# Router top-k stage: per-tile logit hand-off, selection mask and softmax preparation

A Trainium2 kernel in raw Bass, reviewed for correctness before it was run.

## The reference

~~~python
import jax, jax.numpy as jnp
from jax import lax
import numpy as np
D_MODEL = 1024
BATCH = 1
SEQ = 256
DEPTH = 1
DEC_BATCH = 8
DEC_SEQ = 8
PAST_LEN = 2048
PAGE_SIZE = 128
LRU_WIDTH = D_MODEL
LRU_HEADS = 16
LRU_BLOCK = LRU_WIDTH // LRU_HEADS
LRU_C = 8.0
CONV_A_WIDTH = 4
SC_WIDTH = D_MODEL
CONV_B_WIDTH = 3
IN_WIDTH = 2 * LRU_WIDTH + 3 * SC_WIDTH + 2 * D_MODEL
N_EXPERTS = 32
TOP_K = 4
D_FF = D_MODEL
SWIGLU_LIMIT = 7.0
SWIGLU_ALPHA = 1.702
MOE_BLOCK = 128
LN_EPS = 1e-5
DEEPNORM_ALPHA = (2.0 * DEPTH) ** 0.25
DEEPNORM_BETA = (8.0 * DEPTH) ** -0.25
kernel_name = "hawk_shortconv_moe_deepnorm_step"
def layernorm(x, g, b):
    xf = x.astype(jnp.float32)
    mu = jnp.mean(xf, axis=-1, keepdims=True)
    var = jnp.mean(jnp.square(xf - mu), axis=-1, keepdims=True)
    y = (xf - mu) * lax.rsqrt(var + LN_EPS) * g.astype(jnp.float32) + b.astype(jnp.float32)
    return y.astype(x.dtype)
def causal_dwconv(x, buf, w):
    width = w.shape[0]
    s = x.shape[1]
    xp = jnp.concatenate([buf.astype(x.dtype), x], axis=1)
    y = xp[:, 0:s] * w[0]
    for k in range(1, width):
        y = y + xp[:, k:k + s] * w[k]
    return y, xp[:, -(width - 1):]
def rglru(x, wa, ba, wx, bx, lam, h0):
    bsz, s, _ = x.shape
    xb = x.reshape(bsz, s, LRU_HEADS, LRU_BLOCK)
    r = jax.nn.sigmoid((jnp.einsum("bshi,hij->bshj", xb, wa).reshape(bsz, s, LRU_WIDTH) + ba).astype(jnp.float32))
    i = jax.nn.sigmoid((jnp.einsum("bshi,hij->bshj", xb, wx).reshape(bsz, s, LRU_WIDTH) + bx).astype(jnp.float32))
    log_a = -LRU_C * r * jax.nn.softplus(-lam.astype(jnp.float32))
    a = jnp.exp(log_a)
    b = jnp.sqrt(-jnp.expm1(2.0 * log_a)) * (i * x.astype(jnp.float32))
    b = b.at[:, 0].add(a[:, 0] * h0.astype(jnp.float32))
    def combine(left, right):
        a_l, b_l = left
        a_r, b_r = right
        return a_l * a_r, a_r * b_l + b_r
    _, h = lax.associative_scan(combine, (a, b), axis=1)
    return h.astype(x.dtype), h[:, -1].astype(x.dtype)
def moe_ffn(x, router_w, router_b, w_gu, b_gu, w_down, b_down):
    bsz, s, d = x.shape
    t = bsz * s
    x2 = x.reshape(t, d)
    logits = x2.astype(jnp.float32) @ router_w.astype(jnp.float32) + router_b.astype(jnp.float32)
    top_vals, top_idx = lax.top_k(logits, TOP_K)
    gates = jax.nn.softmax(top_vals, axis=-1).astype(x.dtype)
    n_assign = t * TOP_K
    flat_e = top_idx.reshape(n_assign).astype(jnp.int32)
    flat_tok = jnp.repeat(jnp.arange(t, dtype=jnp.int32), TOP_K)
    flat_w = gates.reshape(n_assign)
    order = jnp.argsort(flat_e)
    sorted_e = flat_e[order]
    counts = jnp.zeros((N_EXPERTS,), jnp.int32).at[flat_e].add(1)
    padded = (counts + MOE_BLOCK - 1) // MOE_BLOCK * MOE_BLOCK
    start = jnp.cumsum(counts) - counts
    end_pad = jnp.cumsum(padded)
    start_pad = end_pad - padded
    dest = start_pad[sorted_e] + jnp.arange(n_assign, dtype=jnp.int32) - start[sorted_e]
    n_blocks = -(-n_assign // MOE_BLOCK) + N_EXPERTS
    n_rows = n_blocks * MOE_BLOCK
    row_tok = jnp.full((n_rows,), t, jnp.int32).at[dest].set(flat_tok[order])
    row_w = jnp.zeros((n_rows,), x.dtype).at[dest].set(flat_w[order])
    block_e = jnp.minimum(
        jnp.searchsorted(end_pad, jnp.arange(n_blocks, dtype=jnp.int32) * MOE_BLOCK, side="right"),
        N_EXPERTS - 1)
    x_rows = jnp.concatenate([x2, jnp.zeros((1, d), x.dtype)], axis=0)[row_tok]
    x_rows = x_rows.reshape(n_blocks, MOE_BLOCK, d)
    def expert_block(args):
        xb, e = args
        gu = xb @ w_gu[e] + b_gu[e]
        gate = jnp.minimum(gu[:, :D_FF], SWIGLU_LIMIT)
        up = jnp.clip(gu[:, D_FF:], -SWIGLU_LIMIT, SWIGLU_LIMIT)
        h = (up + 1.0) * (gate * jax.nn.sigmoid(SWIGLU_ALPHA * gate))
        return h @ w_down[e] + b_down[e]
    y_rows = lax.map(expert_block, (x_rows, block_e)).reshape(n_rows, d)
    y = jax.ops.segment_sum(y_rows * row_w[:, None], row_tok, num_segments=t + 1)[:t]
    return y.reshape(bsz, s, d)
def hybrid_layer(x, h0, conv_a_buf, sc_buf, w_in, b_in, conv_a_w, conv_a_b, lru_wa, lru_ba, lru_wx, lru_bx,
                 lru_lambda, conv_b_w, w_out, ln1_g, ln1_b, router_w, router_b, w_gu, b_gu, w_down, b_down,
                 ln2_g, ln2_b):
    proj = x @ w_in + b_in
    splits = [LRU_WIDTH, 2 * LRU_WIDTH, 2 * LRU_WIDTH + SC_WIDTH, 2 * LRU_WIDTH + 2 * SC_WIDTH,
              2 * LRU_WIDTH + 3 * SC_WIDTH, 2 * LRU_WIDTH + 3 * SC_WIDTH + D_MODEL]
    xa, ga, b_gate, c_gate, v_sc, m_a, m_b = jnp.split(proj, splits, axis=-1)
    xa_c, conv_a_new = causal_dwconv(xa, conv_a_buf, conv_a_w)
    h, h_last = rglru(xa_c + conv_a_b, lru_wa, lru_ba, lru_wx, lru_bx, lru_lambda, h0)
    y_a = h * jax.nn.gelu(ga)
    u_c, sc_new = causal_dwconv(c_gate * v_sc, sc_buf, conv_b_w)
    y_b = b_gate * u_c
    mixed = (jax.nn.sigmoid(m_a) * y_a + jax.nn.sigmoid(m_b) * y_b) @ w_out
    x = layernorm(DEEPNORM_ALPHA * x + mixed, ln1_g, ln1_b)
    x = layernorm(DEEPNORM_ALPHA * x + moe_ffn(x, router_w, router_b, w_gu, b_gu, w_down, b_down), ln2_g, ln2_b)
    return x, h_last, conv_a_new, sc_new
def setup_inputs(seed: int = 0) -> dict:
    key = jax.random.key(seed)
    ks = jax.random.split(key, 26)
    nrm = lambda k, shape, scale: scale * jax.random.normal(k, shape, jnp.float32)
    u = jax.random.uniform(ks[9], (DEPTH, LRU_WIDTH), jnp.float32, 0.9, 0.999)
    a0 = u ** (1.0 / LRU_C)
    lru_lambda = jnp.log(a0) - jnp.log1p(-a0)
    return {
        "x_prompt": nrm(ks[0], (BATCH, SEQ, D_MODEL), 1.0),
        "x_sample": nrm(ks[1], (DEC_BATCH, DEC_SEQ, D_MODEL), 1.0),
        "state_rglru_h": nrm(ks[2], (DEPTH, DEC_BATCH, LRU_WIDTH), 0.5),
        "state_rglru_conv": nrm(ks[3], (DEPTH, DEC_BATCH, CONV_A_WIDTH - 1, LRU_WIDTH), 1.0),
        "state_shortconv": nrm(ks[4], (DEPTH, DEC_BATCH, CONV_B_WIDTH - 1, SC_WIDTH), 1.0),
        "w_in": nrm(ks[5], (DEPTH, D_MODEL, IN_WIDTH), D_MODEL ** -0.5),
        "b_in": nrm(ks[6], (DEPTH, IN_WIDTH), 0.02),
        "conv_a_w": nrm(ks[7], (DEPTH, CONV_A_WIDTH, LRU_WIDTH), CONV_A_WIDTH ** -0.5),
        "conv_a_b": nrm(ks[8], (DEPTH, LRU_WIDTH), 0.02),
        "lru_wa": nrm(ks[10], (DEPTH, LRU_HEADS, LRU_BLOCK, LRU_BLOCK), LRU_BLOCK ** -0.5),
        "lru_ba": nrm(ks[11], (DEPTH, LRU_WIDTH), 0.02),
        "lru_wx": nrm(ks[12], (DEPTH, LRU_HEADS, LRU_BLOCK, LRU_BLOCK), LRU_BLOCK ** -0.5),
        "lru_bx": nrm(ks[13], (DEPTH, LRU_WIDTH), 0.02),
        "lru_lambda": lru_lambda,
        "conv_b_w": nrm(ks[14], (DEPTH, CONV_B_WIDTH, SC_WIDTH), CONV_B_WIDTH ** -0.5),
        "w_out": nrm(ks[15], (DEPTH, D_MODEL, D_MODEL), DEEPNORM_BETA * D_MODEL ** -0.5),
        "ln1_g": 1.0 + nrm(ks[16], (DEPTH, D_MODEL), 0.02),
        "ln1_b": nrm(ks[17], (DEPTH, D_MODEL), 0.02),
        "router_w": nrm(ks[18], (DEPTH, D_MODEL, N_EXPERTS), D_MODEL ** -0.5),
        "router_b": nrm(ks[19], (DEPTH, N_EXPERTS), 0.01),
        "w_gu": nrm(ks[20], (DEPTH, N_EXPERTS, D_MODEL, 2 * D_FF), D_MODEL ** -0.5),
        "b_gu": nrm(ks[21], (DEPTH, N_EXPERTS, 2 * D_FF), 0.02),
        "w_down": nrm(ks[22], (DEPTH, N_EXPERTS, D_FF, D_MODEL), DEEPNORM_BETA * D_FF ** -0.5),
        "b_down": nrm(ks[23], (DEPTH, N_EXPERTS, D_MODEL), 0.02),
        "ln2_g": 1.0 + nrm(ks[24], (DEPTH, D_MODEL), 0.02),
        "ln2_b": nrm(ks[25], (DEPTH, D_MODEL), 0.02),
    }
def reference(x_prompt, x_sample, state_rglru_h, state_rglru_conv, state_shortconv, w_in, b_in, conv_a_w,
              conv_a_b, lru_wa, lru_ba, lru_wx, lru_bx, lru_lambda, conv_b_w, w_out, ln1_g, ln1_b, router_w,
              router_b, w_gu, b_gu, w_down, b_down, ln2_g, ln2_b):
    xp, xs = x_prompt, x_sample
    bp = x_prompt.shape[0]
    hp_l, cp_l, sp_l, hs_l, cs_l, ss_l = [], [], [], [], [], []
    for l in range(DEPTH):
        params = (w_in[l], b_in[l], conv_a_w[l], conv_a_b[l], lru_wa[l], lru_ba[l], lru_wx[l], lru_bx[l],
                  lru_lambda[l], conv_b_w[l], w_out[l], ln1_g[l], ln1_b[l], router_w[l], router_b[l],
                  w_gu[l], b_gu[l], w_down[l], b_down[l], ln2_g[l], ln2_b[l])
        h0 = jnp.zeros((bp, LRU_WIDTH), xp.dtype)
        ca0 = jnp.zeros((bp, CONV_A_WIDTH - 1, LRU_WIDTH), xp.dtype)
        cb0 = jnp.zeros((bp, CONV_B_WIDTH - 1, SC_WIDTH), xp.dtype)
        xp, hp, cp, sp = hybrid_layer(xp, h0, ca0, cb0, *params)
        xs, hs, cs, ss = hybrid_layer(xs, state_rglru_h[l], state_rglru_conv[l], state_shortconv[l], *params)
        hp_l.append(hp); cp_l.append(cp); sp_l.append(sp)
        hs_l.append(hs); cs_l.append(cs); ss_l.append(ss)
    return (xp, xs, jnp.stack(hp_l), jnp.stack(cp_l), jnp.stack(sp_l), jnp.stack(hs_l), jnp.stack(cs_l),
            jnp.stack(ss_l))
_drawn_inputs = setup_inputs
def setup_inputs(seed=0):
    import zlib
    import numpy as np
    out = dict(_drawn_inputs(seed))
    spreads = {}
    factors = {'lru_ba': 8.0,
     'lru_bx': 7.129,
     'router_b': 3.084,
     'b_gu': 8.0,
     'b_down': 6.379,
     'ln2_g': 2.85,
     'ln2_b': 2.807}
    for name, (base, spread) in spreads.items():
        noise = np.random.default_rng([zlib.crc32(name.encode()), seed]).standard_normal(out[name].shape)
        drawn = base * np.exp(spread * noise) if base else spread * noise
        out[name] = __import__('jax').numpy.asarray(drawn.astype(out[name].dtype))
    for name, factor in factors.items():
        out[name] = (out[name] * factor).astype(out[name].dtype)
    return out
~~~

## The kernel before

This version produced NaN or inf:

~~~text
NonfiniteError: x_tok_55 has 2048 nonfinite elements, 16.666666666666664%
~~~

Parts that the change does not touch are left out, as marked.

~~~python
from contextlib import ExitStack
import concourse.bass as bass
from concourse import mybir
P = 128
D = 1024
KC = D // P
SEQ, DB, DS = 256, 8, 8
NS = DB * DS
T = SEQ + NS
TILES = [(0, P), (P, P), (2 * P, NS)]
IN_W = 7 * D
NP = 7 * KC
RING = 4
PB = 4
SLOTS, UNITS = 10, 6
WIDE = 4 * D
LOOP = 14
ALONE = (0, LOOP, LOOP + 2)
AHEAD = 3
NE, TOPK, FF = 32, 4, 1024
ROWS = 64
MAX_EXTRA = T * TOPK // ROWS
NB = (T + ROWS - 1) // ROWS
HALF = 512
ALPHA = 2.0 ** 0.25
EPS = 1e-5
LIMIT, SW_ALPHA = 7.0, 1.702
XA, GA, BG, CG, V, MA, MB = range(7)
ORDER = [XA, CG, V, GA, BG, MA, MB]
CAW, CAB, LBA, LBX, LAM, CBW, BIN = 0, 32, 40, 48, 56, 64, 88
NPRM = BIN + 7 * KC
ALU = mybir.AluOpType
ACT = mybir.ActivationFunctionType
AX_X = mybir.AxisListType.X
# ... lines 35 to 39 left out
XB, TB, CB = 2, 3, (4, 6, 4)
LAST_SUMS = ((1, 6), (0, 4), (2, 0))
T_ORDER = (2, 0, 1)
XT_BANK = {2: 5, 0: 0, 1: 2}
PREV, LIST = LOOP - 1, 24
LOWEST, HIGHEST = -3.0e38, 3.0e38
# ... lines 46 to 52 left out
def hybrid_layer(nc, x_prompt, x_sample, state_h, state_conv, state_sc, w_in, b_in, conv_a_w,
# ... lines 54 to 58 left out
    with ctx:
        def sb(name, shape, dt=F32):
            return ctx.enter_context(nc.sbuf_tensor(name, shape, dt))
        def sem(name):
            return ctx.enter_context(nc.semaphore(name))
        base = -(-nc.sbuf_base // 32) * 32
        size = (nc.sbuf_usable_end - base) // 32 * 32
        ctx.enter_context(nc.sbuf_tensor("arena", [P, size // 4], F32))
        slot = 4 * WIDE
        XT, X1 = SLOTS * slot, SLOTS * slot + 12 * D
        MID = X1 + 12 * D
        MID_SIZE = 10 * D
# ... lines 71 to 136 left out
        PS = ctx.enter_context(nc.psum_tensor("PS", [P, 8, HALF], F32))
# ... lines 138 to 166 left out
        def route(n):
            rat[0] += n
            assert rat[0] <= D
            return x_tok[:, 2, rat[0] - n:rat[0]]
        lg = route(120).rearrange("p (t e) -> p t e", t=3)
        left = route(120).rearrange("p (t e) -> p t e", t=3)
        route(96)
        mask = place("mask", [P, 3, NE], XT + 8 * D + 4 * (rat[0] - 96), F32R)
        mask_f = mask[:, :, :].bitcast(F32)
        ext, incl, excl = (route(32) for _ in range(3))
        top = route(24).rearrange("p (t k) -> p t k", t=3)
        ek = route(96).rearrange("p (t e) -> p t e", t=3)
        es = route(3)
        tab = route(64).rearrange("p (a e) -> p a e", a=2)
# ... lines 181 to 203 left out
        var_ok, std_ok, x1_ok = sem("var_ok"), sem("std_ok"), sem("x1_ok")
        x1_turned, x1T_ok, lg_done, lg_taken = (sem(n) for n in ("x1_turned", "x1T_ok", "lg_done", "lg_taken"))
        top_ok, exp_ok = sem("top_ok"), sem("exp_ok")
        mask_ok, rank_done, gate_ok = sem("mask_ok"), sem("rank_done"), sem("gate_ok")
        consts_r, cnt_done = sem("consts_r"), sem("cnt_done")
        pos_ok, pos_turned, posT_ok = sem("pos_ok"), sem("pos_turned"), sem("posT_ok")
# ... lines 210 to 232 left out
        def _(sp):
# ... lines 234 to 238 left out
            def rows_of_unit(n, e):
                u, e = n % UNITS, ds(n // UNITS, 1) if e is None else ds(e, 1)
                if u < 4:
                    return 2, w_gu[0, e, 2 * u * P:2 * (u + 1) * P, :].rearrange("a (p j) n -> p (a j) n", j=2)
                u -= 4
                return 4, w_down[0, e, 4 * u * P:4 * (u + 1) * P, :].rearrange("a (p j) n -> p (a j) n", j=4)
            def load_unit(n, e=None):
                k, src = rows_of_unit(n, e)
                sp.dma_start(ring[:, n % SLOTS, :].rearrange("p (j n) -> p j n", j=k), src)\
                  .then_inc(unit_in[n % SLOTS], 16)
            def load_half(n, j):
                sp.dma_start(ring[:, n, j * 2 * D:(j + 1) * 2 * D], rows_of_unit(n, None)[1][:, j, :])\
                  .then_inc(unit_in[n], 16)
            load_piece(0)
            sp.dma_start(x_tok[:, 0:2, :], x_prompt[0].rearrange("(t p) d -> p t d", p=P)).then_inc(x_in, 16)
            sp.dma_start(x_tok[0:NS, 2, :], x_sample.rearrange("b s d -> (b s) d")).then_inc(x_in, 16)
            load_piece(1)
            rows = 0
# ... lines 257 to 266 left out
            sp.wait_ge(zero_ok, 1)
            for a, w in enumerate((lru_wa, lru_wx)):
                for j in range(2):
                    sp.dma_start(wab[64 * j:64 * j + 64, a, :, 64 * j:64 * j + 64],
# ... lines 271 to 285 left out
            sp.dma_start(rw[:, :, :], router_w[0].rearrange("(k p) e -> p k e", p=P)).then_inc(misc_in, 16)
            sp.dma_start(rb[:, :], router_b[0:1, :].to_broadcast([P, NE])).then_inc(misc_in, 16)
            sp.dma_start(ln_g, ln1_g[0:1, :].to_broadcast([P, D])).then_inc(ln_in, 16)
            for j in range(4):
                if j < 2:
# ... lines 291 to 295 left out
            load_unit(4)
            sp.dma_start(ln_b, ln1_b[0:1, :].to_broadcast([P, D])).then_inc(ln_in, 16)
            load_unit(6)
            sp.wait_ge(block_ok, KC + 1)
# ... lines 300 to 324 left out
            sp.wait_ge(used, n_more * (2 * UNITS) + (UNITS * NE - SLOTS + 1))
            sp.dma_start(ln2g, ln2_g[0:1, :].to_broadcast([P, D])).then_inc(ln2_in, 16)
            sp.dma_start(ln2b, ln2_b[0:1, :].to_broadcast([P, D])).then_inc(ln2_in, 16)
            for q, (t, _) in enumerate(LAST_SUMS):
                t0, n = TILES[t]
                if q < 2:
                    sp.wait_ge(out_ok, q + 1)
# ... lines 332 to 337 left out
        def _(pool):
# ... lines 339 to 342 left out
            pool.affine_select(out=ident[:, :], in_=ident[:, :], compare_op=ALU.not_equal, fill=1.0,
                               base=0, pattern=[[-1, P]], channel_multiplier=1).then_inc(const_ok, 1)
            pool.affine_select(out=upper[:, :], in_=upper[:, :], compare_op=ALU.is_gt, fill=0.0,
                               base=0, pattern=[[1, P]], channel_multiplier=-1).then_inc(const_ok, 1)
            pool.memset(wab, 0.0).then_inc(zero_ok, 1)
            pool.iota(iota, pattern=[[1, ROWS]], base=1, channel_multiplier=0,
                      allow_small_or_imprecise_dtypes=True).then_inc(const_ok, 1)
            pool.iota(row_no[:, :], pattern=[[0, 1]], base=0, channel_multiplier=1,
                      allow_small_or_imprecise_dtypes=True).then_inc(const_ok, 1)
            for q, (t, _) in enumerate(LAST_SUMS[:2]):
                n = TILES[t][1]
                pool.wait_ge(scaled_ok, q + 1)
                pool.tensor_tensor(x1[0:n, t, :], x1[0:n, t, :], ln2g[0:n, :], ALU.mult).then_inc(pool_own, 1)
# ... lines 356 to 358 left out
        def _(act):
# ... lines 360 to 393 left out
                    act.activation(xa_s[:, :, 3:11], sm(ps), ACT.Identity, bias=bias).then_inc(proj_taken, 1)
                elif m in (CG, V, BG):
                    if m == CG:
                        act.wait_ge(block_ok, c + 1)
                    act.activation({CG: cgt, V: vt, BG: bgt}[m], ps, ACT.Identity, bias=bias).then_inc(proj_taken, 1)
                elif m == GA:
                    act.activation(gel, ps, ACT.Gelu_apprx_tanh, bias=bias).then_inc(proj_taken, 1)
                else:
                    dst, o = (tma, c) if m == MA else (tmb, KC + c)
                    act.activation(dst, ps, ACT.Tanh, bias=bhalf[:, o:o + 1], scale=0.5).then_inc(proj_taken, 1)
                if j == 6:
                    act.wait_ge(gates_done, 2 * c + 2)
                    act.activation(ti, PS[:, 7, 0:T], ACT.Tanh, bias=ghalf[:, KC + c:KC + c + 1], scale=0.5)\
                       .then_inc(gates_taken, 1)
                    act.activation(tr, PS[:, 6, 0:T], ACT.Tanh, bias=ghalf[:, c:c + 1], scale=0.5)\
                       .then_inc(gates_taken, 1)
                    act.wait_ge(gates_taken, 2 * c + 4)
                    act.activation(tr, tr, ACT.Tanh, bias=sp2[:, c:c + 1], scale=sp2[:, c:c + 1]).then_inc(t_ok, 1)
                    act.wait_ge(t_ok, c + 1)
                    act.activation(sq, tr, ACT.Sqrt).then_inc(sq_ok, 1)
            def turned(q):
                t0, n = TILES[T_ORDER[q]]
                act.wait_ge(x1_turned, q + 1)
                b = XT_BANK[T_ORDER[q]]
                if n == P:
                    src = PS[:, b:b + 2, :].rearrange("p a (k m) -> p (a k) m", m=P)
                else:
                    src = PS[:, b, :].rearrange("p (k m) -> p k m", m=n)
                act.activation(xT[:, :, t0:t0 + n], src, ACT.Copy).then_inc(x1T_ok, 1)
            act.wait_ge(wout_done, 1)
            act.activation(x1[0:NS, 2, HALF:D], PS[64:64 + NS, 4, :], ACT.Copy).then_inc(shifted, 1)
            for q, t in enumerate(T_ORDER):
                n = TILES[t][1]
                act.wait_ge(var_ok, q + 1)
                act.activation(mv[0:n, t, 3:4], mv[0:n, t, 2:3], ACT.Sqrt).then_inc(std_ok, 1)
                if q == 1:
                    turned(0)
            turned(1)
            act.wait_ge(so_turned, 1)
            act.activation(so_rows.rearrange("r (a n) -> r a n", a=2), PS[0:54, 6:8, :], ACT.Copy)\
               .then_inc(so_ok, 1)
            turned(2)
            act.wait_ge(so_ok, 1)
            row = 0
            for dst, n in ((h_prompt[0], 1), (h_sample[0], 8), (conv_prompt[0, 0], 3),
                           (conv_sample[0].rearrange("b j d -> (b j) d"), 24), (sc_prompt[0, 0], 2),
                           (sc_sample[0].rearrange("b j d -> (b j) d"), 16)):
                act.dma_start(dst, so_rows[row:row + n, :]).then_inc(so_out, 16)
                row += n
            act.wait_ge(top_ok, 1)
            act.activation(ek, ek, ACT.Exp).then_inc(exp_ok, 1)
            def take_xg(count):
                act.wait_ge(xg_done, count)
                act.activation(xg_sb, PS[:, XB, :], ACT.Copy).then_inc(xg_ok, 1)
            def take_xgT(count):
                act.wait_ge(tx_done, count)
                act.activation(xgT_f, PS[:, TB, :], ACT.Copy).then_inc(xgT_ok, 1)
            take_xg(1)
            take_xgT(1)
            act.wait_ge(pos_turned, 1)
            act.activation(posT4[:, :], PS[:, 6, 0:T], ACT.Copy).then_inc(posT_ok, 1)
            act.wait_ge(gate_turned, 1)
            act.activation(gT_hi[:, :], PS[:, 7, 0:T], ACT.Copy).then_inc(gT_ok, 1)
            def one_expert(i, it):
                act.wait_ge(gm_ok, 2 * it + (i + 1))
                act.activation(th, gm, ACT.Tanh, scale=SW_ALPHA / 2).then_inc(th_ok, 1)
                if i + 1 < NE:
                    take_xg(2 * it + (rows_in(i) + 1))
                act.wait_ge(ht_done, 2 * it + (i + 1))
                act.activation(hT_f, PS[:, TB, :], ACT.Copy, scale=0.5).then_inc(hT_ok, 1)
                if i + 1 < NE:
                    take_xgT(2 * it + (rows_in(i) + 1))
                act.wait_ge(used, 2 * UNITS * it + UNITS * (i + 1))
                for a in range(2):
                    act.activation(y_rows(a, 0), PS[64 * a:64 * a + 64, XB, :], ACT.Copy).then_inc(yhi_ok, 1)
            for i in range(LOOP):
                one_expert(i, 0)
            act.wait_ge(items_ok, 1)
            n_loop = act.value_load(pairs[0:1, 0:1], min_val=1, max_val=1 + MAX_EXTRA // 2)
            n_more = act.value_load(pairs[0:1, 1:2], min_val=0, max_val=MAX_EXTRA // 2)
            with act.Fori(0, n_loop) as it:
                for i in range(LOOP, LOOP + 2):
                    one_expert(i, it)
            take_xg(2 * n_more + rows_in(LOOP + 2))
            take_xgT(2 * n_more + rows_in(LOOP + 2))
            for i in range(LOOP + 2, NE):
                one_expert(i, n_more)
            for q, (t, bank) in enumerate(LAST_SUMS):
                n = TILES[t][1]
                act.wait_ge(var_ok, q + 4)
                act.activation(mv[0:n, t, 3:4], mv[0:n, t, 2:3], ACT.Sqrt).then_inc(std_ok, 1)
                if q < 2:
                    act.wait_ge(spread_ok, q + 1)
                    act.activation(x1[0:n, t, :], y_acc[0:n, t, :], ACT.Identity, bias=mv[0:n, t, 6:7],
                                   scale=mv[0:n, t, 4:5])\
                       .then_inc(scaled_ok, 1)
            act.wait_ge(so_out, 96)
        @block.tensor
        def _(pe):
# ... lines 493 to 500 left out
            for k in range(KC):
                if k >= 6:
                    pe.wait_ge(proj_taken, k - 5)
                    pe.wait_ge(xlo_ok, k - 5)
                for t, (t0, n) in enumerate(TILES):
                    last = pe.transpose(PS[:, k % 6, t0:t0 + n], x_tok[0:n, t, k * P:(k + 1) * P], ident[0:n, 0:n])
                last.then_inc(x_turned, 1)
# ... lines 508 to 515 left out
            with pe.Fori(0, KC // PB) as g:
                for q in range(7 * PB):
# ... lines 518 to 520 left out
                    for k in range(KC):
                        if q == 0 and k == KC - 1:
                            pe.wait_ge(xlo_ok, KC)
                        for n, (w, x) in enumerate(((w_hi, x_hi), (w_hi, x_lo), (w_lo, x_hi))):
                            last = mm(PS[:, j % 6, 0:T], w[:, q % RING, k, :], x[:, k, :],
                                      start=(k == 0 and n == 0), stop=(k == KC - 1 and n == 2))
# ... lines 527 to 531 left out
                        for a in range(2):
                            mm(PS[:, 6 + a, 0:T], wcur[:, a, :], xc, start=True, stop=True).then_inc(gates_done, 1)
            pe.wait_ge(proj_taken, KC + 7 * KC)
            def project(t, a, ks):
                t0, n = TILES[t]
                out = PS[64 * a:64 * a + n, 4, :] if t == 2 else PS[0:n, 2 * t + a, :]
                for k in ks:
                    last = mm(out, mixT[:, k, t0:t0 + n], slot_out[:, k // 2, k % 2, a * HALF:(a + 1) * HALF],
                              start=(k == 0), stop=(k == KC - 1))
                return last
            for k in range(KC - 1):
                pe.wait_ge(block_ok, k + 2)
                pe.wait_ge(wout_in[k // 2], 16)
                for a in range(2):
                    project(2, a, [k])
            project(0, 0, range(KC - 1))
            pe.wait_ge(block_ok, KC + 1)
            for a in range(2):
                last = project(2, a, [KC - 1])
            last.then_inc(wout_done, 1)
            project(0, 0, [KC - 1]).then_inc(wout_done, 1)
            for t, a in ((0, 1), (1, 0), (1, 1)):
                project(t, a, range(KC)).then_inc(wout_done, 1)
            def turn_x1(q):
                n = TILES[T_ORDER[q]][1]
                pe.wait_ge(x1_ok, q + 1)
                for k in range(KC):
                    b = XT_BANK[T_ORDER[q]] + (k * n) // HALF
                    o = (k * n) % HALF
                    last = pe.transpose(PS[:, b, o:o + n], x1[0:n, T_ORDER[q], k * P:(k + 1) * P], ident[0:n, 0:n])
                last.then_inc(x1_turned, 1)
            def logits(q):
                t = T_ORDER[q]
                t0, n = TILES[t]
                out = PS[0:n, 4, t * NE:(t + 1) * NE]
                mm(out, ones[0:1, 0:n], rb[0:1, :], start=True, stop=False)
                if q == 2:
                    keep_busy(2, 1)
                pe.wait_ge(x1T_ok, q + 1)
                for k in range(KC):
                    last = mm(out, xT[:, k, t0:t0 + n], rw[:, k, :], start=False, stop=(k == KC - 1))
                return last
            pe.wait_ge(misc_in, 32)
            turn_x1(0)
            turn_x1(1)
            pe.wait_ge(gates_taken, 2 + 2 * KC)
            for k in range(KC):
                last = pe.transpose(PS[0:54, 6 + k // 4, (k % 4) * P:(k % 4 + 1) * P], so[:, k, :], ident[:, :])
            last.then_inc(so_turned, 1)
            logits(0)
            logits(1)
            keep_busy(3, 1)
            turn_x1(2)
            logits(2).then_inc(lg_done, 1)
            keep_busy(12, 1)
            pe.wait_ge(mask_ok, 1)
            pe.wait_ge(consts_r, 1)
            mm(PS[:, 5, 0:3 * NE], upper_r[:, :], mask[:, :, :].rearrange("p t e -> p (t e)"), start=True, stop=False)
            mm(PS[:, 5, NE:3 * NE], ones_r[:, :], mask[:, 0:2, :].rearrange("p t e -> p (t e)"),
               start=False, stop=False)
            mm(PS[:, 5, 2 * NE:3 * NE], ones_r[:, :], mask[:, 0, :], start=False, stop=True).then_inc(rank_done, 1)
            for t in range(3):
                last = mm(PS[:, 5, 3 * NE:4 * NE], ones_r[:, :], mask[:, t, :], start=(t == 0), stop=(t == 2))
            last.then_inc(cnt_done, 1)
            pe.wait_ge(so_ok, 1)
            def gather(count):
                pe.wait_ge(oh_ok, count)
                for t, (t0, n) in enumerate(TILES):
                    for a in range(2):
                        last = mm(PS[64 * a:64 * a + 64, XB, :], onehot[0:n, t, :],
                                  x1[0:n, t, a * HALF:(a + 1) * HALF], start=(t == 0), stop=(t == 2))
                last.then_inc(xg_done, 1)
            def turn_x(src, done):
                for v in range(2):
                    for j in range(2):
                        last = pe.transpose(PS[:, TB, (2 * v + j) * P:(2 * v + j + 1) * P],
                                            src[:, 2 * P * v + j:2 * P * (v + 1):2], ident[:, :])
                last.then_inc(done, 1)
            def turn_h(src, done):
                for j in range(4):
                    last = pe.transpose(PS[:, TB, j * P:(j + 1) * P], src[:, j:HALF:4], ident[:, :])
                last.then_inc(done, 1)
            def combine(t, par, bank):
                t0, n = TILES[t]
                for a in range(2):
                    last = mm(PS[0:n, bank + a, :], onehotT[:, par, t0:t0 + n], ys[:, a, :], start=True, stop=True)
                last.then_inc(c_done, 1)
            keep_busy(3, 1)
            gather(1)
            pe.wait_ge(g4_ok, 1)
            for t, (t0, n) in enumerate(TILES):
                last = pe.transpose(PS[:, 7, t0:t0 + n], gate4[0:n, t], ident[0:n, 0:n])
            last.then_inc(gate_turned, 1)
            pe.wait_ge(tab_ok, 1)
            for a in range(2):
                last = mm(PS[0:1, 5, 128 + a * NE:128 + (a + 1) * NE], tabc[:, a:a + 1], ident[:, 0:NE],
                          start=True, stop=True)
            last.then_inc(tab_done, 1)
            pe.wait_ge(xg_ok, 1)
            turn_x(xg_sb, tx_done)
            pe.wait_ge(pos_ok, 1)
            for t, (t0, n) in enumerate(TILES):
                last = pe.transpose(PS[:, 6, t0:t0 + n], pos4[0:n, t], ident[0:n, 0:n])
            last.then_inc(pos_turned, 1)
# ... lines 636 to 643 left out
            def gated_bias(t, bank):
                t0, n = TILES[t]
                for a in range(2):
                    rows = slice(64 * a, 64 * a + 64)
# ... lines 648 to 722 left out
        def _(dve):
# ... lines 724 to 726 left out
            def split_low(q):
                dve.wait_ge(hi_ok, q + 1)
                dve.tensor_tensor(w_lo[:, q % RING], raw[:, q % RING], w_hi[:, q % RING].bitcast(F32),
                                  ALU.subtract).then_inc(lo_ok, 1)
            dve.wait_ge(const_ok, 3)
            dve.tensor_copy(upper_r[:, :], upper[:, :])
            dve.tensor_copy(ones_r[:, :], ones[:, :]).then_inc(consts_r, 1)
            split_low(0)
            for k in range(KC):
                dve.wait_ge(proj_taken, k + 1)
                dve.tensor_tensor(x_lo[:, k, :], PS[:, k % 6, 0:T], x_hi[:, k, :].bitcast(F32), ALU.subtract)\
                   .then_inc(xlo_ok, 1)
            split_low(1)
            dve.wait_ge(gates_taken, 1)
            dve.tensor_scalar(bhalf, prm[:, BIN + MA * KC:BIN + (MA + 2) * KC], 0.5, None, ALU.mult)
            dve.tensor_scalar(ghalf, prm[:, LBA:LBA + 2 * KC], 0.5, None, ALU.mult)
            lam = prm[:, LAM:LAM + KC]
            ez, ab, s1, q = (spt[:, k, :] for k in range(4))
            link(dve.tensor_scalar(q, lam, -1.0, None, ALU.mult))
            dve.tensor_tensor(ab, lam, q, ALU.max).then_inc(prm_ok, 1)
            link(dve.tensor_scalar(sp2, q, 0.0, None, ALU.max))
            split_low(2)
            dve.wait_ge(prm_ok, 2)
            link(dve.tensor_scalar(s1, ez, 2.0, None, ALU.add))
            link(dve.reciprocal(q, s1))
            link(dve.tensor_tensor(s1, ez, q, ALU.mult))
            link(dve.tensor_tensor(ab, s1, s1, ALU.mult))
            link(dve.tensor_scalar(q, ab, 1.0 / 17, None, ALU.mult))
            for d in range(15, 1, -2):
                link(dve.scalar_tensor_tensor(out=q, in0=q, scalar=1.0 / d, in1=ab, op0=ALU.add, op1=ALU.mult))
            link(dve.scalar_tensor_tensor(out=q, in0=q, scalar=1.0, in1=s1, op0=ALU.add, op1=ALU.mult))
            link(dve.scalar_tensor_tensor(out=q, in0=q, scalar=2.0, in1=sp2, op0=ALU.mult, op1=ALU.add))
            dve.tensor_scalar(sp2, q, 2.0, None, ALU.mult).then_inc(prm_ok, 1)
            dve.wait_ge(gates_taken, 2)
            dve.memset(small[:, :], 0.0).then_inc(block_ok, 1)
# ... lines 762 to 767 left out
            for c in range(KC):
# ... lines 769 to 798 left out
                link(dve.tensor_tensor(cv_s[:, :, 2:2 + DS], sm(cgt), sm(vt), ALU.mult))
                dve.tensor_scalar(pr(uc), cv_p[:, 0:SEQ], par(CBW, c), None, ALU.mult)
                link(dve.tensor_scalar(sm(uc), cv_s[:, :, 0:DS], par(CBW, c), None, ALU.mult))
                for j in range(1, 3):
                    stt(pr(uc), cv_p[:, j:j + SEQ], par(CBW + 8 * j, c), pr(uc), ALU.mult, ALU.add)
# ... lines 804 to 814 left out
                stt(ti, ti, 1.0, xc, ALU.add, ALU.mult)
                link(dve.tensor_scalar(aa, tr, 1.0, None, ALU.add))
                ahead(10)
                link(dve.reciprocal(rr, aa))
# ... lines 819 to 822 left out
                link(dve.tensor_tensor(small[:, :], sm(aa)[:, :, 0], state(0, 8), ALU.mult))
                dve.memset(sm(aa)[:, :, 0], 0.0)
                link(dve.tensor_tensor(sm(ti)[:, :, 0], sm(ti)[:, :, 0], small[:, :], ALU.add))
                link(dve.tensor_tensor_scan(hh, aa, ti, 0.0, ALU.mult, ALU.add))
                dve.tensor_copy(rows_of(0, 1), hh[:, SEQ - 1:SEQ])
                dve.tensor_copy(rows_of(1, 8), sm(hh)[:, :, DS - 1])
                link(dve.tensor_tensor(tma, tma, hh, ALU.mult))
                dve.tensor_tensor(mixT[:, ds(c, 1), :].rearrange("p a t -> p (a t)"), tma, tmb, ALU.add)\
                   .then_inc(block_ok, 1)
                if c == 1:
                    dve.wait_ge(bias_hi, 1)
                    for a in range(2):
                        rows = slice(64 * a + 32, 64 * a + 64)
                        whole = bias4[rows, :, :].rearrange("p b n -> p (b n)")
                        last = dve.tensor_tensor(whole, bias_raw[rows, :], whole.bitcast(F32), ALU.subtract)
                    last.then_inc(bias_ok, 1)
            def statistics(t, n, src, h):
                link(dve.bn_stats(stat[0:n, t, h, :], src[:, h, :]))
            def normalise(t, n, src, count, g, b):
                link(dve.bn_aggr(mv[0:n, t, 0:2], stat[0:n, t, :, :]))
                dve.tensor_scalar(mv[0:n, t, 2:3], mv[0:n, t, 1:2], (4 if count < 3 else 1) * EPS, None, ALU.add)\
                   .then_inc(var_ok, 1)
                dve.wait_ge(var_ok, count + 1)
                if b is not None:
                    stt(halves(x1[0:n, t, :]), src, mv[0:n, t, 0:1], halves(g[0:n, :]), ALU.subtract, ALU.mult)
                dve.wait_ge(std_ok, count + 1)
                v, r, w = (mv[0:n, t, k:k + 1] for k in (2, 4, 5))
                link(dve.reciprocal(r, mv[0:n, t, 3:4]))
                link(stt(w, r, v, r, ALU.mult, ALU.mult))
                link(dve.tensor_scalar(w, w, -0.5, 1.5, ALU.mult, ALU.add))
                link(dve.tensor_tensor(r, r, w, ALU.mult))
                if b is None:
                    return stt(mv[0:n, t, 6:7], mv[0:n, t, 0:1], -1.0, r, ALU.mult, ALU.mult)
                return stt(x1[0:n, t, :], x1[0:n, t, :], r, b[0:n, :], ALU.mult, ALU.add)
            dve.wait_ge(ln_in, 32)
            for q, t in enumerate(T_ORDER):
                n = TILES[t][1]
                for h in range(2):
                    dve.wait_ge(wout_done, 1 if t == 2 else 2 * t + 2 + h)
                    cols = slice(h * HALF, (h + 1) * HALF)
                    if t == 2 and h == 1:
                        dve.wait_ge(shifted, 1)
                        mixed = x1[0:n, t, cols]
                    else:
                        mixed = PS[0:n, 2 * t + h, :]
                    link(stt(x1[0:n, t, cols], x_tok[0:n, t, cols], 2 * ALPHA, mixed, ALU.mult, ALU.add))
                    statistics(t, n, halves(x1[0:n, t, :]), h)
                normalise(t, n, halves(x1[0:n, t, :]), q, ln_g, ln_b).then_inc(x1_ok, 1)
            dve.wait_ge(wout_done, 5)
            dve.memset(lg[:, :, NE:], LOWEST)
            dve.memset(items[0:1, :, :], 0.0).then_inc(zero_ok, 1)
            id4 = ident[:, :].rearrange("p (a h e) -> p a h e", a=2, h=2)
            dve.tensor_tensor(where4[:, :, :], id4[:, :, 0, :], id4[:, :, 1, :], ALU.add)
            link(dve.tensor_scalar(shift, iota[:, 0:NB + 1], -1.0, float(ROWS), ALU.add, ALU.mult))
            for a in range(2):
                rows = slice(a * ROWS, (a + 1) * ROWS)
                dve.tensor_scalar(row_at[rows, :], shift[rows, :], row_no[rows, 0:1], float(1 - a * ROWS),
                                  ALU.add, ALU.add)
            dve.wait_ge(zero_ok, 2)
            dve.tensor_copy(items[0:1, 0, 0:3], iota[0:1, PREV - 1:PREV + 2])
            dve.wait_ge(lg_done, 1)
            dve.wait_ge(x1_ok, 3)
            link(dve.tensor_copy(lg[:, :, 0:NE], PS[:, 4, 0:3 * NE].rearrange("p (t e) -> p t e", t=3)))
            for t in range(3):
                last = dve.max(top[:, t, :], lg[:, t, 0:NE])
            link(last)
            dve.tensor_tensor(ek, lg[:, :, 0:NE], top[:, :, 0:1].to_broadcast([P, 3, NE]), ALU.subtract)\
               .then_inc(top_ok, 1)
            link(dve.memset(top[:, :, TOPK:], LOWEST))
            for t in range(3):
                last = dve.match_replace(left[:, t, :], top[:, t, :], lg[:, t, :], HIGHEST)
            link(last)
            link(dve.tensor_tensor(mask[:, :, :], left[:, :, 0:NE], lg[:, :, 0:NE], ALU.is_gt))
            dve.memset(mask_f[NS:P, 2, :], 0.0).then_inc(mask_ok, 1)
            dve.memset(pos4, 0.0)
            dve.wait_ge(mask_ok, 1)
            dve.wait_ge(exp_ok, 1)
            link(dve.tensor_tensor(ek, ek, mask_f, ALU.mult))
            link(dve.tensor_reduce(es, ek, AX_X, ALU.add))
            dve.wait_ge(rank_done, 1)
            link(stt(posm[:, :, :], PS[:, 5, 0:3 * NE].rearrange("p (t e) -> p t e", t=3), 1.0, mask_f, ALU.add, ALU.mult))
            def pick(par, e, b=None):
                for t in range(3):
                    if b is None:
                        dve.tensor_scalar(onehot[:, t, :], iota, posm[:, t, e:e + 1], None, ALU.is_equal)
                    else:
                        dve.tensor_scalar(onehot[:, t, :], iota, shift[:, ds(b, 1)], posm[:, t, ds(e, 1)],
                                          ALU.add, ALU.is_equal)
                dve.tensor_copy(esel4[:, par], where4[:, :, ds(e, 1)].to_broadcast([P, 2, ROWS])).then_inc(oh_ok, 1)
            pick(0, 0)
            for h in range(2):
                last = dve.tensor_copy(pos4[:, :, h, 0, :], posm[:, :, :])
            last.then_inc(pos_ok, 1)
            link(dve.reciprocal(es, es))
            dve.tensor_tensor(gate[:, :, :], ek, es.unsqueeze(2).to_broadcast([P, 3, NE]), ALU.mult).then_inc(gate_ok, 1)
            dve.wait_ge(gate_ok, 1)
            dve.tensor_copy(gate4, gate[:, :, :].unsqueeze(2).to_broadcast([P, 3, 4, NE])).then_inc(g4_ok, 1)
            dve.wait_ge(cnt_done, 1)
            cnt = PS[:, 5, 3 * NE:4 * NE]
            link(dve.tensor_scalar(ext, cnt, float(ROWS), None, ALU.is_gt))
            for b in range(2, NB):
                link(stt(ext, cnt, float(b * ROWS), ext, ALU.is_gt, ALU.add))
            link(dve.tensor_tensor_scan(incl, ones[:, 0:NE], ext, 0.0, ALU.mult, ALU.add))
            link(dve.tensor_tensor(excl, incl, ext, ALU.subtract))
            link(dve.tensor_scalar(low, excl, row_no[:, 0:1], None, ALU.is_le))
            link(stt(hit, incl, row_no[:, 0:1], low, ALU.is_gt, ALU.mult))
            dve.tensor_tensor(tab[:, 0, :], hit, iota[:, 0:NE], ALU.mult)
            link(stt(low, excl, row_no[:, 0:1], hit, ALU.subtract, ALU.mult))
            link(stt(tab[:, 1, :], hit, float(NB - 1), low, ALU.mult, ALU.add))
            dve.tensor_reduce(tabc, tab, AX_X, ALU.add).then_inc(tab_ok, 1)
            link(dve.tensor_scalar(prf[0:1, 0:10], iota[0:1, 0:20:2], incl[0:1, NE - 1:NE], None, ALU.is_le))
            link(dve.tensor_reduce(prf[0:1, 10:11], prf[0:1, 0:10], AX_X, ALU.add))
            dve.tensor_scalar(pairs[0:1, 0:1], prf[0:1, 10:11], 1.0, None, ALU.add)
            dve.tensor_copy(pairs[0:1, 1:2], prf[0:1, 10:11])
            dve.wait_ge(tab_done, 1)
            dve.tensor_scalar(items[0:1, 0, 3:LIST], PS[0:1, 5, 128:128 + LIST - 3], -1.0, 0.0, ALU.add, ALU.max)
            dve.tensor_scalar(items[0:1, 1, 3:LIST], PS[0:1, 5, 128 + NE:128 + NE + LIST - 3], -1.0, float(NB),
                              ALU.mult, ALU.add).then_inc(items_ok, 1)
            def add(t, e, count, bank):
                n = TILES[t][1]
                dve.wait_ge(c_done, count)
                return stt(halves(y_acc[0:n, t, :]), PS[0:n, bank:bank + 2, :], gate[0:n, t, ds(e, 1)],
                           halves(y_acc[0:n, t, :]), ALU.mult, ALU.add)
# ... lines 946 to 949 left out
            def begin(t, count, bank):
                n = TILES[t][1]
                dve.wait_ge(c_done, count)
                return stt(halves(y_acc[0:n, t, :]), halves(x1[0:n, t, :]), ALPHA, PS[0:n, bank:bank + 2, :],
                           ALU.mult, ALU.add)
            def low_part(count):
                for a in range(2):
                    dve.wait_ge(yhi_ok, count * 2 + (a - 1))
                    last = dve.tensor_tensor(y_rows(a, 1), PS[64 * a:64 * a + 64, XB, :], y_rows(a, 0).bitcast(F32),
                                             ALU.subtract)
                last.then_inc(ylo_ok, 1)
            def one_expert(i, it, before, row, following):
                s = i % 2
                if i == 0:
                    dve.wait_ge(gT_ok, 1)
                    dve.tensor_tensor(gT_lo[:, :], PS[:, 7, 0:T], gT_hi[:, :].bitcast(F32), ALU.subtract)\
                       .then_inc(gT_ok, 1)
                elif i != LOOP + 2:
# ... lines 968 to 971 left out
                dve.wait_ge(used, 2 * UNITS * it + (UNITS * i + 4))
                dve.tensor_scalar(gm, gm, LIMIT, None, ALU.min).then_inc(gm_ok, 1)
                link(dve.tensor_scalar(up, up, LIMIT, -LIMIT, ALU.min, ALU.max))
                dve.wait_ge(spread_done, 2 * it + (i + 1))
                dve.tensor_scalar(onehotT[:, s, :], PS[:, TB, 0:T], row, None, ALU.is_equal).then_inc(ohT_ok, 1)
                dve.wait_ge(th_ok, 2 * it + (i + 1))
                link(stt(th, th, 1.0, gm, ALU.add, ALU.mult))
                stt(th, up, 1.0, th, ALU.add, ALU.mult).then_inc(h_ok, 1)
                if i == 0:
                    dve.wait_ge(so_out, 96)
                    dve.wait_ge(items_ok, 1)
                for q, t in enumerate((2, 1, 0)):
                    count = 6 * it + (3 * i + q + 1)
                    last = begin(t, count, CB[t]) if i == 0 else add(t, before, count, CB[t])
# ... lines 986 to 1008 left out
            link = Chain(dve, dve_end)
            for q, (t, bank) in enumerate(LAST_SUMS):
                n = TILES[t][1]
                link(add(t, NE - 1, 6 * n_more + (3 * NE + q + 1), bank))
                y = halves(y_acc[0:n, t, :])
                for h in range(2):
                    statistics(t, n, y, h)
                if q < 2:
                    normalise(t, n, y, q + 3, None, None).then_inc(spread_ok, 1)
                else:
                    normalise(t, n, y, q + 3, ln2g, ln2b).then_inc(last_ok, 1)
_INS = ["x_prompt", "x_sample", "state_rglru_h", "state_rglru_conv", "state_shortconv", "w_in", "b_in", "conv_a_w",
        "conv_a_b", "lru_wa", "lru_ba", "lru_wx", "lru_bx", "lru_lambda", "conv_b_w", "w_out", "ln1_g", "ln1_b",
        "router_w", "router_b", "w_gu", "b_gu", "w_down", "b_down", "ln2_g", "ln2_b"]
_OUTS = [(1, SEQ, D), (DB, DS, D), (1, 1, D), (1, 1, 3, D), (1, 1, 2, D), (1, DB, D), (1, DB, 3, D), (1, DB, 2, D)]
def kernel(**inputs):
# ... lines 1025 to 1030 left out
    for name in _INS:
        a = _np.ascontiguousarray(inputs[name])
        arrays[f"in_{name}"] = a
        args.append(nc.dram_tensor(f"in_{name}", a.shape, _mybir.dt.from_np(a.dtype), kind="ExternalInput").ap())
    for i, shape in enumerate(_OUTS):
        args.append(nc.dram_tensor(f"out_{i}", shape, _mybir.dt.float32, kind="ExternalOutput").ap())
# ... lines 1037 to 1040 left out
~~~

## The change

The routing stage used to wait for the logits of all three token tiles and then run copy, max, match-replace and mask over all of them at once. The change signals `lg_done` after each tile, so VectorE can select experts for the sample tile and the first prompt tile while TensorE still works on the last one. Only the valid rows of each tile are copied out of PSUM, and the unused half of the 64-row sample tile is zero-filled beforehand. ScalarE takes the exponentials once all three tiles have signalled `top_ok`.

~~~diff
--- before.py
+++ after.py
@@ -439,9 +439,9 @@
                            (conv_sample[0].rearrange("b j d -> (b j) d"), 24), (sc_prompt[0, 0], 2),
                            (sc_sample[0].rearrange("b j d -> (b j) d"), 16)):
                 act.dma_start(dst, so_rows[row:row + n, :]).then_inc(so_out, 16)
                 row += n
-            act.wait_ge(top_ok, 1)
+            act.wait_ge(top_ok, 3)
             act.activation(ek, ek, ACT.Exp).then_inc(exp_ok, 1)
             def take_xg(count):
                 act.wait_ge(xg_done, count)
                 act.activation(xg_sb, PS[:, XB, :], ACT.Copy).then_inc(xg_ok, 1)
@@ -577,10 +577,10 @@
             pe.wait_ge(gates_taken, 2 + 2 * KC)
             for k in range(KC):
                 last = pe.transpose(PS[0:54, 6 + k // 4, (k % 4) * P:(k % 4 + 1) * P], so[:, k, :], ident[:, :])
             last.then_inc(so_turned, 1)
-            logits(0)
-            logits(1)
+            logits(0).then_inc(lg_done, 1)
+            logits(1).then_inc(lg_done, 1)
             keep_busy(3, 1)
             turn_x1(2)
             logits(2).then_inc(lg_done, 1)
             keep_busy(12, 1)
@@ -868,8 +868,9 @@
                     link(stt(x1[0:n, t, cols], x_tok[0:n, t, cols], 2 * ALPHA, mixed, ALU.mult, ALU.add))
                     statistics(t, n, halves(x1[0:n, t, :]), h)
                 normalise(t, n, halves(x1[0:n, t, :]), q, ln_g, ln_b).then_inc(x1_ok, 1)
             dve.wait_ge(wout_done, 5)
+            dve.memset(lg[:, 2, 0:NE], 0.0)
             dve.memset(lg[:, :, NE:], LOWEST)
             dve.memset(items[0:1, :, :], 0.0).then_inc(zero_ok, 1)
             id4 = ident[:, :].rearrange("p (a h e) -> p a h e", a=2, h=2)
             dve.tensor_tensor(where4[:, :, :], id4[:, :, 0, :], id4[:, :, 1, :], ALU.add)
@@ -879,22 +880,22 @@
                 dve.tensor_scalar(row_at[rows, :], shift[rows, :], row_no[rows, 0:1], float(1 - a * ROWS),
                                   ALU.add, ALU.add)
             dve.wait_ge(zero_ok, 2)
             dve.tensor_copy(items[0:1, 0, 0:3], iota[0:1, PREV - 1:PREV + 2])
-            dve.wait_ge(lg_done, 1)
             dve.wait_ge(x1_ok, 3)
-            link(dve.tensor_copy(lg[:, :, 0:NE], PS[:, 4, 0:3 * NE].rearrange("p (t e) -> p t e", t=3)))
-            for t in range(3):
-                last = dve.max(top[:, t, :], lg[:, t, 0:NE])
-            link(last)
-            dve.tensor_tensor(ek, lg[:, :, 0:NE], top[:, :, 0:1].to_broadcast([P, 3, NE]), ALU.subtract)\
-               .then_inc(top_ok, 1)
-            link(dve.memset(top[:, :, TOPK:], LOWEST))
-            for t in range(3):
-                last = dve.match_replace(left[:, t, :], top[:, t, :], lg[:, t, :], HIGHEST)
-            link(last)
-            link(dve.tensor_tensor(mask[:, :, :], left[:, :, 0:NE], lg[:, :, 0:NE], ALU.is_gt))
-            dve.memset(mask_f[NS:P, 2, :], 0.0).then_inc(mask_ok, 1)
+            for q, t in enumerate(T_ORDER):
+                n = TILES[t][1]
+                dve.wait_ge(lg_done, q + 1)
+                link(dve.tensor_copy(lg[0:n, t, 0:NE], PS[0:n, 4, t * NE:(t + 1) * NE]))
+                link(dve.max(top[:, t, :], lg[:, t, 0:NE]))
+                dve.tensor_scalar(ek[:, t, :], lg[:, t, 0:NE], top[:, t, 0:1], None, ALU.subtract).then_inc(top_ok, 1)
+                link(dve.memset(top[:, t, TOPK:], LOWEST))
+                link(dve.match_replace(left[:, t, :], top[:, t, :], lg[:, t, :], HIGHEST))
+                last = dve.tensor_tensor(mask[:, t, :], left[:, t, 0:NE], lg[:, t, 0:NE], ALU.is_gt)
+                if t == 2:
+                    link(last)
+                    link(dve.memset(mask_f[NS:P, 2, :], 0.0))
+            last.then_inc(mask_ok, 1)
             dve.memset(pos4, 0.0)
             dve.wait_ge(mask_ok, 1)
             dve.wait_ge(exp_ok, 1)
             link(dve.tensor_tensor(ek, ek, mask_f, ALU.mult))
~~~

## The check

The check is the build for the chip, then a run in the instruction-level simulator with its race detector on. The run must end, and the outputs must be finite and agree with the reference within bounds. The ways it can end:

A. it passes
B. a data race: two accesses to the same memory (SBUF, PSUM or DRAM) that nothing orders, a PSUM bank conflict among them
C. a semaphore race: a wait that different increments can meet, or an increment or clear that is not ordered with a wait and can change what the wait sees
D. deadlock or hang: instructions wait on each other for ever, whether the build finds the cycle, the simulator stops, or the run times out
E. NaN or inf turns up in an output or on the way
F. wrong values: finite, but they differ from the reference by more than the check allows
G. a read of memory that was never written or still holds another tile's data, or an access out of bounds
H. the build refuses the kernel: no space, an operand or instruction that the hardware rules do not allow, or a check of the builder such as low-precision accumulation
I. the chip stops the program with an error

## The review, before the run

**Semaphore counts.** `lg_done` is raised once by each of `logits(0)`, `logits(1)` and `logits(2)`, all on TensorE and in program order. VectorE waits for `q + 1` = 1, 2, 3, and the tile order is `T_ORDER` on both sides. `top_ok` rises three times against `act.wait_ge(top_ok, 3)`. `mask_ok` rises once, on the last `is_gt` (t = 1). All waits can be met. `logits(2)` depends on `x1_ok` 3, which is raised before the new loop, so there is no cycle.

**Same-engine ordering.** The fill `dve.memset(lg[:, 2, 0:NE], 0.0)` precedes the `items` memset that raises `zero_ok`, and `dve.wait_ge(zero_ok, 2)` stands before the copy. Copy, max, the `top` memset and match_replace are each linked. The subtract reads `top[:, t, 0:1]` while the memset writes `top[:, t, TOPK:]`, so these are disjoint. For t = 2 the mask is linked before its lower rows are cleared, and that memset is linked too. The masks of tiles 2 and 0 precede the instruction that raises `mask_ok`. `ek` passes to ScalarE through `top_ok` and returns through `exp_ok`. These are safe.

**Uninitialised reads.** `x_sample` fills only rows 0–63 of `x_tok[:, 2, :]`, where `lg` lives. The zero fill makes rows 64–127 of `lg[:, 2, 0:NE]` defined, and the pad columns are set to `LOWEST`. `top`, `left`, `ek` and `mask` are written on all 128 rows. Indices and shapes fit: `lg` and `left` have 40 columns per tile, `top` has 8.

**PSUM bank 4.** VectorE now reads `PS[0:n, 4, ...]` after `lg_done` 1 or 2, while TensorE may write other columns of that bank for the next tile. Nothing makes TensorE wait for those reads. The Trainium skill's PSUM page calls overlapping access to one bank and quadrant a collision even at disjoint columns. In time, `keep_busy(3, 1)` and eight transposes stand between `logits(1)` and the opening matmul of `logits(2)`, so actual overlap is possible but unlikely. The old code already had unordered use of bank 5: the count matmuls follow `rank_done` while VectorE reads the ranks. This is a real weakness, but not the most certain failure.

**Padded rows in the softmax.** This place deserves the least trust. On rows 64–127 of tile 2, zero logits give `ek` = 0, and Exp gives 1. The code then runs `dve.memset(mask_f[NS:P, 2, :], 0.0)`, and afterwards `dve.tensor_tensor(ek, ek, mask_f, ALU.mult)`. All 32 entries of `ek` become 0 on those rows. `dve.tensor_reduce(es, ek, AX_X, ALU.add)` gives `es` = 0 there, and `dve.reciprocal(es, es)` gives inf. The gate multiply reads `es.unsqueeze(2).to_broadcast([P, 3, NE])` and forms 0 × inf = NaN.

The earlier report fits this exactly. The broadcast view has 128 × 3 × 32 = 12288 elements. The bad ones number 64 × 32 = 2048, which is 16.67 %, and `es` comes from `route(3)`, a slice of `x_tok`. The old logits do not explain the report: rows 64–127 of bank 4 held finite results of `project(2, 1, ...)`.

The change replaces finite stale logits with zeros, but the mask still zeroes those rows before the sum. Nothing clamps `es` or limits the reciprocal to valid rows. Later readers use `gate[0:n, t, ...]` and `gate4[0:n, t]`, so valid tokens would not be hurt, but a check for non-finite values on the way sees this one.

**Numerics on valid rows.** Max, subtraction, match-replace and mask do the same arithmetic as before, tile by tile. Nothing there suggests wrong finite values.

Chances: A 6 %, B 15 %, C 1 %, D 1 %, E 73 %, F 1 %, G 1 %, H 1 %, I 1 %.

Forecast: E

## The result

The version failed with a data race.

~~~text
PsumBankConflict: PSUM bank conflict (core 0): DVE READ(PS) and the earlier PE WRITE(PS) both use PSUM bank 4, partitions 0-31, and nothing orders them: the earlier instruction is PE instruction #1508 and engine DVE is only synchronized with PE instructions through #1499. Two engines may not access one 2048-byte PSUM bank within the same 32-partition quadrant at the same time, reads included and whether or not their bytes overlap (here partitions 0-127 on PE and 0-63 on DVE): the bank is one single-ported RAM per partition and the hardware does not arbitrate. On trn2 the NEFF runs to completion and NRT reports TRAINIUM_NC_ERROR_TYPE_PSUM_COLLISION (NRT_EXEC_COMPLETED_WITH_ERR, code 1004), a colliding read can return corrupted data and a colliding Activation or DVE write is mostly dropped; measured for every pairing of a PE write, an Activation read or write and a DVE read or write in one block, clean across quadrants and across banks. Order the two with a semaphore wait, or put them on different banks. (neuron-cc's scheduler fences such pairs, in a pass concourse does not run; Tile serializes the accesses to each PSUM bank.)
Prior Instruction I-2920 :  PE Matmult out=[dt.float32@PS_set+2048:[[4096, 128], [1, 32]]] in=[dt.float32@rw_74_set+224:[[256, 128], [1, 32]], dt.float32@xT_62_set+2240:[[2560, 128], [1, 128]]] start_tensor_calc=False stop_tensor_calc=True tile_size=(128, 128) tile_position=(0, 0)  update:S[lg_done]++1
Current Instruction I-6829 : DVE TensorCopy wait:S[lg_done]>=1 out=[dt.float32@x_tok_55_set+2128:[[3072, 64], [1, 32]]] in=[dt.float32@PS_set+2112:[[4096, 64], [1, 32]]]  update:S[dve_own]++1
~~~

## The repair

A later version passed the same check. Against the failing version:

~~~diff
--- before.py
+++ after.py
@@ -35,18 +35,19 @@
 F32 = mybir.dt.float32
 F32R = mybir.dt.float32r
 I32 = mybir.dt.int32
 U32 = mybir.dt.uint32
 ds = bass.ds
 XB, TB, CB = 2, 3, (4, 6, 4)
 LAST_SUMS = ((1, 6), (0, 4), (2, 0))
 T_ORDER = (2, 0, 1)
 XT_BANK = {2: 5, 0: 0, 1: 2}
+LG_BANK = {2: 4, 0: 5, 1: 0}
 PREV, LIST = LOOP - 1, 24
 LOWEST, HIGHEST = -3.0e38, 3.0e38
 class Chain:
     def __init__(self, eng, sem):
         self.eng, self.sem, self.n, self.off = eng, sem, 0, 0
     def __call__(self, ins):
         ins.then_inc(self.sem, 1)
         self.n += 1
         self.eng.wait_ge(self.sem, self.off + self.n)
@@ -557,19 +558,19 @@
                 pe.wait_ge(x1_ok, q + 1)
                 for k in range(KC):
                     b = XT_BANK[T_ORDER[q]] + (k * n) // HALF
                     o = (k * n) % HALF
                     last = pe.transpose(PS[:, b, o:o + n], x1[0:n, T_ORDER[q], k * P:(k + 1) * P], ident[0:n, 0:n])
                 last.then_inc(x1_turned, 1)
             def logits(q):
                 t = T_ORDER[q]
                 t0, n = TILES[t]
-                out = PS[0:n, 4, t * NE:(t + 1) * NE]
+                out = PS[0:n, LG_BANK[t], t * NE:(t + 1) * NE]
                 mm(out, ones[0:1, 0:n], rb[0:1, :], start=True, stop=False)
                 if q == 2:
                     keep_busy(2, 1)
                 pe.wait_ge(x1T_ok, q + 1)
                 for k in range(KC):
                     last = mm(out, xT[:, k, t0:t0 + n], rw[:, k, :], start=False, stop=(k == KC - 1))
                 return last
             pe.wait_ge(misc_in, 32)
             turn_x1(0)
@@ -585,19 +586,19 @@
             logits(2).then_inc(lg_done, 1)
             keep_busy(12, 1)
             pe.wait_ge(mask_ok, 1)
             pe.wait_ge(consts_r, 1)
             mm(PS[:, 5, 0:3 * NE], upper_r[:, :], mask[:, :, :].rearrange("p t e -> p (t e)"), start=True, stop=False)
             mm(PS[:, 5, NE:3 * NE], ones_r[:, :], mask[:, 0:2, :].rearrange("p t e -> p (t e)"),
                start=False, stop=False)
             mm(PS[:, 5, 2 * NE:3 * NE], ones_r[:, :], mask[:, 0, :], start=False, stop=True).then_inc(rank_done, 1)
             for t in range(3):
-                last = mm(PS[:, 5, 3 * NE:4 * NE], ones_r[:, :], mask[:, t, :], start=(t == 0), stop=(t == 2))
+                last = mm(PS[:, 4, 3 * NE:4 * NE], ones_r[:, :], mask[:, t, :], start=(t == 0), stop=(t == 2))
             last.then_inc(cnt_done, 1)
             pe.wait_ge(so_ok, 1)
             def gather(count):
                 pe.wait_ge(oh_ok, count)
                 for t, (t0, n) in enumerate(TILES):
                     for a in range(2):
                         last = mm(PS[64 * a:64 * a + 64, XB, :], onehot[0:n, t, :],
                                   x1[0:n, t, a * HALF:(a + 1) * HALF], start=(t == 0), stop=(t == 2))
                 last.then_inc(xg_done, 1)
@@ -879,19 +880,19 @@
                 rows = slice(a * ROWS, (a + 1) * ROWS)
                 dve.tensor_scalar(row_at[rows, :], shift[rows, :], row_no[rows, 0:1], float(1 - a * ROWS),
                                   ALU.add, ALU.add)
             dve.wait_ge(zero_ok, 2)
             dve.tensor_copy(items[0:1, 0, 0:3], iota[0:1, PREV - 1:PREV + 2])
             dve.wait_ge(x1_ok, 3)
             for q, t in enumerate(T_ORDER):
                 n = TILES[t][1]
                 dve.wait_ge(lg_done, q + 1)
-                link(dve.tensor_copy(lg[0:n, t, 0:NE], PS[0:n, 4, t * NE:(t + 1) * NE]))
+                link(dve.tensor_copy(lg[0:n, t, 0:NE], PS[0:n, LG_BANK[t], t * NE:(t + 1) * NE]))
                 link(dve.max(top[:, t, :], lg[:, t, 0:NE]))
                 dve.tensor_scalar(ek[:, t, :], lg[:, t, 0:NE], top[:, t, 0:1], None, ALU.subtract).then_inc(top_ok, 1)
                 link(dve.memset(top[:, t, TOPK:], LOWEST))
                 link(dve.match_replace(left[:, t, :], top[:, t, :], lg[:, t, :], HIGHEST))
                 last = dve.tensor_tensor(mask[:, t, :], left[:, t, 0:NE], lg[:, t, 0:NE], ALU.is_gt)
                 if t == 2:
                     link(last)
                     link(dve.memset(mask_f[NS:P, 2, :], 0.0))
             last.then_inc(mask_ok, 1)
@@ -908,24 +909,25 @@
                         dve.tensor_scalar(onehot[:, t, :], iota, posm[:, t, e:e + 1], None, ALU.is_equal)
                     else:
                         dve.tensor_scalar(onehot[:, t, :], iota, shift[:, ds(b, 1)], posm[:, t, ds(e, 1)],
                                           ALU.add, ALU.is_equal)
                 dve.tensor_copy(esel4[:, par], where4[:, :, ds(e, 1)].to_broadcast([P, 2, ROWS])).then_inc(oh_ok, 1)
             pick(0, 0)
             for h in range(2):
                 last = dve.tensor_copy(pos4[:, :, h, 0, :], posm[:, :, :])
             last.then_inc(pos_ok, 1)
+            link(dve.tensor_scalar(es, es, 1.0, None, ALU.max))
             link(dve.reciprocal(es, es))
             dve.tensor_tensor(gate[:, :, :], ek, es.unsqueeze(2).to_broadcast([P, 3, NE]), ALU.mult).then_inc(gate_ok, 1)
             dve.wait_ge(gate_ok, 1)
             dve.tensor_copy(gate4, gate[:, :, :].unsqueeze(2).to_broadcast([P, 3, 4, NE])).then_inc(g4_ok, 1)
             dve.wait_ge(cnt_done, 1)
-            cnt = PS[:, 5, 3 * NE:4 * NE]
+            cnt = PS[:, 4, 3 * NE:4 * NE]
             link(dve.tensor_scalar(ext, cnt, float(ROWS), None, ALU.is_gt))
             for b in range(2, NB):
                 link(stt(ext, cnt, float(b * ROWS), ext, ALU.is_gt, ALU.add))
             link(dve.tensor_tensor_scan(incl, ones[:, 0:NE], ext, 0.0, ALU.mult, ALU.add))
             link(dve.tensor_tensor(excl, incl, ext, ALU.subtract))
             link(dve.tensor_scalar(low, excl, row_no[:, 0:1], None, ALU.is_le))
             link(stt(hit, incl, row_no[:, 0:1], low, ALU.is_gt, ALU.mult))
             dve.tensor_tensor(tab[:, 0, :], hit, iota[:, 0:NE], ALU.mult)
             link(stt(low, excl, row_no[:, 0:1], hit, ALU.subtract, ALU.mult))
~~~

## Which parts matter

Each of these was run through the same check:

- the repair without its part at lines 922 to 922 (from `cnt = PS[:, 5, 3 * NE:4 * NE]`) of the failing version: passed the check
- the repair without its part at lines 888 to 888 (from `link(dve.tensor_copy(lg[0:n, t, 0:NE], PS[0:n, 4, t * NE:(t + 1) * NE]`) of the failing version: gave wrong values ("output 0 (1, 256, 1024): relative error 3.288e-01 (under 2e-2 is asked for); farthest at (0, 9, 10): -2.117485761642456 for 2.897738456726074 / output 1 (8, 8, 1024): relative error 5.569e-07 (under 2e-2 is asked for); farthest at (4, 1, 984): -2.6461005210876465 for -2.646111488342285 / output 2 (1, 1, 1024): relative error 1.892e-06 (under 2e-2 is asked for); farthest at (0, 0, 14): 1.111937165260315 for 1.1119269132614136")
- the repair without its part at lines 917 to 917 (from `link(dve.reciprocal(es, es))`) of the failing version: produced NaN or inf ("NonfiniteError: x_tok_55 has 2048 nonfinite elements, 16.666666666666664%")
- only the part of the repair at lines 44 to 44 (from `PREV, LIST = LOOP - 1, 24`) of the failing version: failed with a data race, as before
- only the part of the repair at lines 594 to 594 (from `last = mm(PS[:, 5, 3 * NE:4 * NE], ones_r[:, :], mask[:, t, :], start=`) of the failing version: failed with a data race, as before
- only the part of the repair at lines 917 to 917 (from `link(dve.reciprocal(es, es))`) of the failing version: failed with a data race, as before

## Why

**The fault.** All three tiles' logits share one PSUM bank: `out = PS[0:n, 4, t * NE:(t + 1) * NE]`. Before the change, VectorE read the logits there in one copy, after `logits(2)`, the last of the three. The change raises `lg_done` after each tile and lets VectorE read after each one. The semaphore shows that one tile is finished. It does not show that TensorE has left the bank, and TensorE runs straight on:

`logits(0).then_inc(lg_done, 1)`
`logits(1).then_inc(lg_done, 1)`

**The message, counted out.**
- The VectorE copy reads `PS_set+2112`. Bank 4 starts at 4 × 512 = 2048, so this is column 64 = 2 × 32. That is tile 2 on 64 rows, the first trip of `T_ORDER`, and it waits for `lg_done>=1`.
- The TensorE write goes to `PS_set+2048`, tile 0's columns. Its operands lie at `rw` + 224 = 7 × 32 and `xT` + 2240 = 7 × 320, so k = 7. It is the last matmul of `logits(1)`.
- `logits(1)` issues one bias matmul and eight more, nine in all. Instruction 1508 less nine is 1499, the point through which VectorE is synchronised. That fits `lg_done` = 1 ending `logits(0)`.

The columns are disjoint, but the bank and the partitions 0–31 are the same. `dve.wait_ge(x1_ok, 3)` does not help, because VectorE raises `x1_ok` itself. `x1T_ok`, which `logits(1)` waits for, comes from ScalarE's copy of x1 and says nothing of this read. The same pattern recurs on the next trip: the read of tile 0 against the matmuls of `logits(2)`. The run stopped before that could show.

**What removes it.** `LG_BANK` together with `out = PS[0:n, LG_BANK[t], ...]` puts the three tiles in banks 4, 5 and 0. Once `lg_done` rises for a tile, TensorE has no further logits for that bank. This is a cure, not a silencing.

The new banks are free in time. Bank 5 held turned tile 2, and `logits(0)` already waited for `x1T_ok` 1. Bank 0 held turned tile 0, and `logits(1)` waited for `x1T_ok` 2. The rank matmuls write bank 5 only after `mask_ok`, which VectorE raises after all its logit reads.

The read at line 888 must follow the writes. Without it the check reported no race but wrong values: output 0 was off by 3.288e-01 and output 1 stayed right. That fits tiles 0 and 1 being read from bank 4, where only tile 2's logits still lie. Adding the `LG_BANK` line alone changes no address, and the race stayed.

**The other parts.**
- Line 917, `ALU.max` with 1.0, cures a second and separate fault. On rows 64–127 of tile 2 the mask is zero, so `es` is 0 and its reciprocal is inf. Without this part the run gave 2048 nonfinite elements. On valid rows the largest logit contributes exp(0) = 1, so `es` is at least 1 and the clamp changes nothing. Alone it left the race.
- The count matmuls move from bank 5 to bank 4. By the same rule they were unordered with the read of the ranks after `rank_done`. Alone this move left the reported race. The repair without it was not run.
- Line 922 reads the counts where they now lie. Without it the check still passed, although `cnt` then reads bank 5, which the counts no longer reach. A possible reason is that no expert here exceeds 64 rows, so the extra-block list is empty either way. No run shows the counts, so this pass does not make the old line right.

**Not settled.** Whether the checker would have reported the bank 5 pair is open. So is the exact instruction that made the version before this one nonfinite; that version had the bank 5 pair too, ahead of the reciprocal, and its message names no race.

## On a chip

It would harm a chip if the two accesses overlap in time: the Trainium skill's PSUM page says a matmul write and a VectorE read of one bank and quadrant raise `PSUM_COLLISION` even at disjoint columns, and the colliding read mostly returns wrong data. Here that could corrupt the sample tile's logits and so its expert choice. Nothing shown tells whether the accesses would meet in a given run; the code only fails to prevent it.

## The review in hindsight

The review named the cause and chose another letter. It wrote that "Nothing makes TensorE wait for those reads" and that disjoint columns do not help, then gave B 15 %.

The step that went wrong is "In time, `keep_busy(3, 1)` and eight transposes stand between `logits(1)` and the opening matmul of `logits(2)`, so actual overlap is possible but unlikely." It has two flaws. It weighed only the read after `lg_done` 2, while the read after `lg_done` 1 faces `logits(1)`, which directly follows `logits(0)` in the code. It also judged by time, whereas a race detector asks whether a semaphore orders the two accesses; the review had already found that none does.

The code also gave a hint of the order of failure. The `tensor_copy` from bank 4 stands before `dve.reciprocal(es, es)` in VectorE's stream, so an unordered read there can be reported first.

The NaN analysis was right as a second fault. The repair without its clamp gave exactly the 2048 nonfinite elements that the review derived.

## What to carry to other kernels

When one completion signal is split into several, so that a reader starts earlier, check that the writer has left the whole PSUM bank and not only the reader's columns. Bank and 32-partition quadrant are the unit; a missing semaphore edge can be reported as a race however unlikely the overlap in time. When two faults are found, follow the reader's instruction stream to see which it reaches first; that is a hint, not proof, of which is reported. A part whose removal still passes may only be untested by the inputs.
